# A change to a kernel

A Trainium2 kernel in Tile. Each change is traced through the code before it is run; then its result is given, and at the end why.

## The inputs

From the reference program:

~~~python
D_MODEL = 1024
BATCH = 1
SEQ = 2048
DEPTH = 1
MIX_WIDTH = D_MODEL
SB_WIDTH = D_MODEL // 2
SB_HEADS = 8
SB_HEAD_DIM = SB_WIDTH // SB_HEADS
POOL_WIDTH = MIX_WIDTH - SB_WIDTH
POOL_WINDOWS = (2, 4, 8, 16)
POOL_GROUPS = len(POOL_WINDOWS)
POOL_GROUP_DIM = POOL_WIDTH // POOL_GROUPS
IN_WIDTH = 3 * SB_WIDTH + POOL_WIDTH
D_FF = -(-8 * D_MODEL // (3 * 256)) * 256
Q_BLOCK = 128
N_MOD = 6
EPS = 1e-6
kernel_name = "hybrid_stickbreak_pool_block"
_drawn_inputs = setup_inputs
def setup_inputs(seed: int = 0) -> dict:
    key = jax.random.key(seed)
    ks = jax.random.split(key, 16)
    f32 = jnp.float32
    def nrm(k, shape, fan_in):
        return jax.random.normal(k, shape, f32) * fan_in ** -0.5
    def gain(k):
        return 1.0 + 0.05 * jax.random.normal(k, (DEPTH, D_MODEL), f32)
    return {
        "x": jax.random.normal(ks[0], (BATCH, SEQ, D_MODEL), f32),
        "c": jax.random.normal(ks[1], (BATCH, D_MODEL), f32),
        "w_cond": nrm(ks[2], (DEPTH, D_MODEL, N_MOD * D_MODEL), D_MODEL),
        "b_cond": 0.01 * jax.random.normal(ks[3], (DEPTH, N_MOD * D_MODEL), f32),
        "g_mix_pre": gain(ks[4]),
        "g_mix_post": gain(ks[5]),
        "w_in": nrm(ks[6], (DEPTH, D_MODEL, IN_WIDTH), D_MODEL),
        "w_pool": nrm(ks[7], (DEPTH, POOL_GROUPS, POOL_GROUP_DIM, POOL_GROUP_DIM), POOL_GROUP_DIM),
        "pool_scale": 1.0 + 0.1 * jax.random.normal(ks[8], (DEPTH, POOL_WIDTH), f32),
        "w_out": nrm(ks[9], (DEPTH, MIX_WIDTH, D_MODEL), MIX_WIDTH),
        "g_ffn_pre": gain(ks[10]),
        "g_ffn_post": gain(ks[11]),
        "w_gate": nrm(ks[12], (DEPTH, D_MODEL, D_FF), D_MODEL),
        "w_up": nrm(ks[13], (DEPTH, D_MODEL, D_FF), D_MODEL),
        "w_down": nrm(ks[14], (DEPTH, D_FF, D_MODEL), D_FF),
    }
def setup_inputs(seed=0):
    import zlib
    import numpy as np
    out = dict(_drawn_inputs(seed))
    spreads = {}
    factors = {'b_cond': 3.724}
    for name, (base, spread) in spreads.items():
        noise = np.random.default_rng([zlib.crc32(name.encode()), seed]).standard_normal(out[name].shape)
        drawn = base * np.exp(spread * noise) if base else spread * noise
        out[name] = __import__('jax').numpy.asarray(drawn.astype(out[name].dtype))
    for name, factor in factors.items():
        out[name] = (out[name] * factor).astype(out[name].dtype)
    return out
~~~

## The kernel

This version passes the check below. Parts that the changes do not touch are left out, as marked.

~~~python
import itertools
from contextlib import ExitStack
import concourse.bass as bass
import concourse.tile as tile
from concourse import mybir
from concourse.masks import make_identity
from concourse._compat import with_exitstack
F32 = mybir.dt.float32
F32R = mybir.dt.float32r
AF = mybir.ActivationFunctionType
ALU = mybir.AluOpType
ET = mybir.EngineType
PSUM = bass.MemoryType.PSUM
DRAM = bass.MemoryType.DRAM
P = 128
S = 2048
D = 1024
KC = D // P
HK = KC // 2
# ... lines 20 to 23 left out
DFF = 2816
NF = DFF // P
TB = 512
NTB = S // TB
NT = S // P
# ... lines 29 to 35 left out
RB = PAIRS - 1
# ... lines 37 to 39 left out
def block_kernel(ctx, tc, x, c, w_cond, b_cond, g_mix_pre, g_mix_post, w_in, w_pool,
# ... lines 41 to 43 left out
    of = out[0]
    w_cond, w_in, w_out = w_cond[0], w_in[0], w_out[0]
    w_gate, w_up, w_down = w_gate[0], w_up[0], w_down[0]
    w_pool = w_pool[0]
    def raw(ap):
        return ap.bitcast(F32)
    def split(hi, lo, src, low=nc.vector):
        nc.scalar.copy(hi, src)
        low.tensor_tensor(lo, src, raw(hi), ALU.subtract)
    def rows(w):
        return w.rearrange("(kc p) n -> p kc n", p=P)
    def mm3(ps, terms, first=True, last=True):
        n = len(terms)
        for i, ((lh, ll), (rh, rl)) in enumerate(terms):
            nc.tensor.matmul(ps, lh, rh, start=first and i == 0, stop=False)
            nc.tensor.matmul(ps, lh, rl, start=False, stop=False)
            nc.tensor.matmul(ps, ll, rh, start=False, stop=last and i == n - 1)
    def open_pool(stack, name, bufs=1, side=None):
        kw = {"side": side} if side else {}
        return stack.enter_context(tc.tile_pool(name=name, bufs=bufs, reuse_waits="tile", **kw))
    dram = ctx.enter_context(tc.tile_pool(name="dram", bufs=1, space=DRAM))
    const = ctx.enter_context(tc.tile_pool(name="const", bufs=1))
    def dt(name, shape):
        return dram.tile(shape, F32, tag=name, name=name)
    qd = [[dt(f"qd{i}_{tb}", [2, P, TB]) for tb in range(NTB)] for i in range(4)]
    kd = [[dt(f"kd{i}_{tb}", [2, P, TB]) for tb in range(NTB)] for i in range(4)]
    vd = [dt(f"vd{i}", [TB, HEADS, P]) for i in range(NTB)]
    mtd = [dt(f"mtd{i}", [KC, P, TB]) for i in range(NTB)]
    mld = [dt(f"mld{i}", [HK, P, TB]) for i in range(NTB)]
    x1d = [dt(f"x1d{i}", [P, D]) for i in range(NT)]
# ... lines 74 to 80 stand in the diff
    gfd = dt("gfd", [P, D])
    ident = const.tile([P, P], F32, tag="ident", name="ident")
    make_identity(nc, ident)
    mhalf = const.tile([P, 1], F32, tag="mhalf", name="mhalf")
    nc.vector.memset(mhalf, -0.5)
    sumsq = const.tile([P, 2 * KC], F32, tag="sumsq", name="sumsq")
    mods = {n: const.tile([P, KC], F32, tag=n, name=n) for n in ("af", "bf")}
    mods["bm"], mods["am"] = sumsq[:, 0:KC], sumsq[:, KC:]
    def lay_out(pool, tags, pad):
        for tag, bufs, words in tags:
# ... lines 91 to 97 stand in the diff
        v = pool.tile([P, 1], F32, tag="rs_v", bufs=2, name=f"{name}_v")
        nc.vector.tensor_scalar(v, ss, 1.0 / D, EPS, ALU.mult, ALU.add)
        r = pool.tile([P, 1], F32, tag="rs_r", bufs=4, name=f"{name}_r")
        nc.gpsimd.tensor_tensor(r, v, mhalf, ALU.pow)
        return r
    def modulated_t(pool, new_ps, xs, a, b, name):
        for half in range(2):
            pt = new_ps(f"{name}_pt{half}")
# ... lines 106 to 112 stand in the diff
                    nc.scalar.activation(h32[:, j, :], pt[:, j * P:(j + 1) * P], AF.Identity,
                                         bias=b[:, kc:kc + 1], scale=a[:, kc:kc + 1])
                else:
                    nc.vector.tensor_scalar(h32[:, j, :], pt[:, j * P:(j + 1) * P],
                                            a[:, kc:kc + 1], b[:, kc:kc + 1], ALU.mult, ALU.add)
            yield slice(4 * half, 4 * half + 4), h32
    ph1 = ExitStack()
    order = ExitStack()
    order.enter_context(tc.manual_schedule(engines={ET.PE, ET.Activation, ET.DVE, ET.Pool}))
    psp = ctx.enter_context(tc.tile_pool(name="ps1", bufs=2, space=PSUM, reuse_waits="tile"))
    c1 = open_pool(ph1, "c1")
# ... lines 124 to 131 left out
    def bank_cycle(*tags):
        tags = itertools.cycle(tags)
        return lambda name: psum(next(tags), 1, name)
# ... lines 135 to 174 left out
        ps = t_ps(f"cp{part}")
# ... lines 176 to 182 left out
        hi, lo = (tokp.tile([P, D], F32R, tag=tag, name=f"gs{part}{tag}") for tag in ("xt", "xs"))
# ... lines 184 to 186 left out
        for _ in range(5):
            yield
        for half in range(2):
# ... lines 190 to 225 left out
        for _ in range(1 if part in (2, 5) else 6):
            yield
        if part in (2, 5):
# ... lines 229 to 235 left out
        for part in (2, 3, 4, 5):
# ... lines 237 to 243 left out
        for _ in end:
            yield
    def normed_rows(tb, j, xs=None):
# ... lines 247 to 250 left out
            xs = tokp.tile([P, D], F32, tag="xs", name=f"xs{tb}_{j}")
# ... lines 252 to 264 left out
    def tokens(tb, k, cols=slice(0, TB)):
# ... lines 266 to 271 left out
        ht[tb] = (pool.tile([P, KC, TB], F32R, tag="hi", name=f"hth{tb}"),
                  pool.tile([P, KC, TB], F32R, tag="lo", name=f"htl{tb}"))
    def put_tokens(tb, j, xs):
        hi, lo = ht[tb]
        cols = slice(j * P, (j + 1) * P)
        for kcs, h32 in modulated_t(tokp, t_ps, xs, mods["am"], mods["bm"], f"x{tb}_{j}"):
# ... lines 278 to 289 left out
        xs = normed_rows(tb, 0)
# ... lines 291 to 296 left out
        pool, tag, bufs = (tokp, "e", 2) if tb < 2 else (wst, "e", 1)
        both = pool.tile([P, 2, TB], F32R, tag=tag, bufs=bufs, name=f"{name}_{tb}")
# ... lines 299 to 312 left out
        def take():
            if m is None:
                nc.scalar.copy(u[:, 16:], ps)
            else:
                nc.scalar.mul(u[:, 16:], ps, 1.0 / win)
                nc.scalar.copy(m, ps)
            if tb == 2:
                nc.scalar.mul(u[:, 0:16], halo[g], 1.0 / win)
            else:
                nc.gpsimd.tensor_copy(u[:, 0:16], halo[g])
            nc.gpsimd.tensor_copy(halo[g], u[:, TB:TB + 16])
        yield take
        prev, step, ahead, n = u, 1, 1, 0
# ... lines 326 to 365 left out
    def chunk_load(chunk, th, pair=None, w32=None):
        kind, m = chunk
        nm = f"w{kind}{m}_{th}"
        if w32 is None:
            w32 = wst.tile([P, KC, P], F32, tag="w32", name=f"{nm}_32")
# ... lines 371 to 374 left out
        return [wsp.tile([P, KC, P], F32R, tag=f"w{n}", name=f"{nm}_{n}") for n in "hl"]
# ... lines 376 to 378 left out
    def chunk_lo(c, part, eng=nc.gpsimd):
        ks = slice(2 * part, 2 * part + 2)
        eng.tensor_tensor(c[2][:, ks, :], c[0][:, ks, :], raw(c[1][:, ks, :]), ALU.subtract)
    def chunk_split(c, part, eng=nc.gpsimd):
# ... lines 383 to 385 left out
        loaded = dict(enumerate(loaded))
        todo = {}
# ... lines 388 to 392 left out
        for at in sorted(at for at in todo if at < 0):
# ... lines 394 to 420 left out
        kind, m = chunk
# ... lines 422 to 450 left out
        done = [0] * len(sides)
        for n, _ in enumerate(main):
# ... lines 453 to 456 left out
        for ops, _, _ in sides:
# ... lines 458 to 461 left out
    early = [hb.tile([P, 4, D], F32, tag=tag, name=f"early_{tag}") for tag in ("hi", "lo")]
# ... lines 463 to 465 left out
    turned = hc.tile([P, KC, TB], F32, tag="hi", name="turned")
    wcs = hc.tile([P, 4, 2, TB], F32, tag="lo", name="wcs")
    loaded = []
# ... lines 469 to 472 left out
    halves = [slice(half * TB, (half + 1) * TB) for half in range(2)]
# ... lines 474 to 478 left out
    ready = [row_load(0, j) for j in range(4)]
# ... lines 480 to 499 left out
        for half in range(2):
# ... lines 501 to 509 left out
    def columns(ps, src, first=0, by=None, start=None):
        by = ones[0:src.shape[0], 0:1] if by is None else by
# ... lines 512 to 516 left out
        both, rest = (t.rearrange("p (m k) -> p m k", m=2)[:, :, ks] for t in (sumsq, colv[:, 0:2 * KC]))
# ... lines 518 to 522 left out
    def modulate(tb, kc, src, lows=()):
        hi, lo = tokens(tb, kc)
        a, b = mods["am"][:, kc:kc + 1], mods["bm"][:, kc:kc + 1]
        h32 = tokp.tile([P, TB], F32, tag="h32", bufs=4, name=f"h{tb}_{kc}")
        nc.scalar.activation(hi, src, AF.Identity, bias=b, scale=a)
# ... lines 528 to 531 left out
        for low in lows:
# ... lines 533 to 549 left out
        ps = first_ps[n, tb]
        for some in parts:
# ... lines 552 to 569 left out
    loaded.append(chunk_load(chunks[2], 0, [tokp.tile([P, KC, P], F32R, tag="xs", name=f"third{n}") for n in "hl"], new_acc(1).rearrange("p (k n) -> p k n", k=KC)))
    late_pieces = [piece_load(1, kc) for kc in range(KC)]
    ht[1] = [hb.tile([P, 2, HK, TB], F32R, tag="hi", name="ht1a")]
# ... lines 573 to 578 left out
    for part in range(2):
# ... lines 580 to 607 left out
        for some in blocks:
# ... lines 609 to 623 left out
    ps1 = psum("w0", 1, "am_columns1")
# ... lines 625 to 630 left out
    columns(ps1, acc, start=False)
# ... lines 632 to 640 left out
    loaded.append(chunk_load(chunks[3], 0, [tokp.tile([P, KC, P], F32R, tag="xt", name=f"fourth{n}") for n in "hl"]))
    loaded.append(chunk_load(chunks[4], 0, ()))
    load_ahead()
    ht[1].append(hc.tile([P, 2, HK, TB], F32R, tag="lo", name="ht1b"))
# ... lines 645 to 662 left out
    spare = hc.tile([P, 4, D], F32, tag="hi", name="spare")
    bias_load(2)
    rest = rest_of_cond()
# ... lines 666 to 681 left out
        for _ in rest:
# ... lines 683 to 705 left out
            wp.append([pool.tile([P, P], F32R, tag=f"wp{n}{g}", bufs=1, name=f"wp{n}{g}") for n in "hl"])
# ... lines 707 to 713 left out
        w32 = hc.tile([P, KC, TB], F32, tag="hi", name="wo32")
        parts = hc.tile([P, 2, 4, TB], F32R, tag="lo", name="wo_parts")
        jobs = [(k, half) for k in (4, 5, 6, 7, 0, 1, 2, 3) for half in range(2)]
        def load(i):
            k, half = jobs[i]
            nc.sync.dma_start(w32[:, i % KC], w_out[k * P:(k + 1) * P, half * TB:(half + 1) * TB])
# ... lines 720 to 725 left out
        for _ in range(6):
# ... lines 727 to 747 left out
        for part in range(4):
# ... lines 749 to 824 left out
        wh = att.tile([P, TB], F32R, tag="wth", bufs=4, name=f"wth{nm}")
        wl = att.tile([P, TB], F32R, tag="wtl", bufs=4, name=f"wtl{nm}")
# ... lines 827 to 831 left out
        first = sc == tb and b == 0
# ... lines 833 to 870 left out
    for _ in range(START // 2):
        next(fill)
    taken = START // 2
    begin = psum("z2", 1, "begin")
    nc.vector.memset(begin, 0.0)
    nc.vector.tensor_copy(begin[:, TB - P:], ident)
    z_ps, t_ps, av_ps, mm_only = bank_cycle(*('z0', 'z1')), bank_cycle(*('w0', 'w1', 'a1')), bank_cycle(*('a0',)), bank_cycle(*('mm',))
    steps = [(u, i) for u in units for i in range(4)]
    def wo_load():
        nonlocal wo_next
# ... lines 881 to 889 stand in the diff
            m32, parts = wst.tile([P, KC, P], F32, tag="w32", name=f"m32_{T}"), (slice(0, KC),)
        else:
            if not m32s:
                m32s.append(op0.tile([P, KC, P], F32, tag="w32", name="m32"))
            m32, parts = m32s[0], (slice(0, HK), slice(HK, KC))
        if T in SEQUENCE[:2]:
            if not l32s:
                both = wst.tile([P, 2, TB], F32R, tag="e", bufs=1, name="l32s")
                l32s.extend(raw(both[:, n]).rearrange("p (k t) -> p k t", k=HK) for n in range(2))
            l32 = l32s.pop(0)
# ... lines 900 to 909 left out
        mh = wsp.tile([P, KC, P], F32R, tag="wh", name=f"mh_{T}")
        ml = wsp.tile([P, KC, P], F32R, tag="wl", name=f"ml_{T}")
        for half in range(2):
# ... lines 913 to 915 left out
    def mix_products(T, mh, ml):
        pss = []
        for nh in range(2):
            cs2 = slice(nh * TB, (nh + 1) * TB)
            pss.append(f_ps(f"mix{T}_{nh}"))
            for k in range(KC):
                mm3(pss[nh], [((mh[:, k, :], ml[:, k, :]), (wo[k][0][:, cs2], wo[k][1][:, cs2]))],
                    first=k == 0, last=k == KC - 1)
# ... lines 924 to 936 left out
    waiting = []
    spent = 0.0
    for n in range(len(steps) + OFF):
        late_values = len(waiting) > LAG and waiting[0][0][1] == waiting[0][0][2] and waiting[0][1] == 0
        if len(waiting) > LAG and not late_values:
            values_step(*waiting.pop(0))
# ... lines 943 to 953 left out
        if late_values:
            values_step(*waiting.pop(0))
# ... lines 956 to 962 left out
        for pool, here in ((hb, not wo and taken >= HB_FREE), (ha, len(wo) == 4 and fill is None)):
            if here:
                hi, lo = (pool.tile([P, 4, D], F32R, tag=tag, name=f"wo_{pool.name}{tag}")
# ... lines 966 to 984 left out
    order.close()
    ph1.close()
    ring = open_pool(ctx, "ring", bufs=RB)
    SBT = S // 2
    NTS = SBT // P
    HF = NF // 2
    used = [0]
    def operand(name):
        used[0] += 1
        pool = fx if fx is not None and used[0] % (RB + 1) == 0 else ring
        return [pool.tile([P, TB], F32R, tag=f"w{n}", bufs=1 if pool is fx else RB, name=f"{name}_{n}") for n in "hl"]
# ... lines 996 to 1007 stand in the diff
    gm = op.tile([P, D], F32, tag="gm", bufs=1, name="gm")
    nc.sync.dma_start(gm, gmd)
    def after_mix(T):
        pss = mixed.pop(T)
        if T == SEQUENCE[-1]:
# ... lines 1013 to 1018 left out
        halves = [slice(nh * TB, (nh + 1) * TB) for nh in range(2)]
# ... lines 1020 to 1030 left out
    def ffn_rows(T, xt, x1):
        s2 = op.tile([P, 1], F32, tag="s2", name=f"s2_{T}")
        nc.scalar.activation(xt, x1, AF.Square, accum_out=s2)
        r2 = rstd_of(op, s2, f"fr{T}")
        if T != SEQUENCE[-1]:
            nc.vector.tensor_scalar_mul(xt, x1, r2)
            return xt
        def scale():
            xs = ft("gf", f"x1s{T}", (P, D))
            nc.vector.tensor_scalar_mul(xs[:, 0:TB], x1[:, 0:TB], r2)
            nc.scalar.mul(xs[:, TB:], x1[:, TB:], r2)
            return xs
        return scale
# ... lines 1044 to 1079 stand in the diff
        turn_back = sb == 1 and j == 0
        def load():
            if kind == "g":
                w32 = ring.tile([P, 2, KC, P], F32, tag="w32", bufs=1, name=f"{name}_32")
                w32 = [w32[:, i] for i in range(2)]
            else:
                w32 = [ft(f"w32{i}", f"{name}_32{i}", (P, KC, P)) for i in range(2)]
            for i, f in enumerate((j, j + HF)):
                (nc.scalar if turn_back else nc.sync).dma_start(w32[i], rows(src)[:, :, f * P:(f + 1) * P])
            st["a11"], st["a12"], st["s1"], st["a22"] = quarters(w32)
        def s3():
            st["s3"] = ft("sr", f"{name}_s3")
            nc.gpsimd.tensor_tensor(st["s3"], st["a11"], st["s1"], ALU.subtract)
        def s1():
            nc.gpsimd.tensor_tensor(st["s1"], st["s1"], st["a22"], ALU.add)
        def s2():
            st["s2"] = ft("sr", f"{name}_s2")
            nc.gpsimd.tensor_tensor(st["s2"], st["s1"], st["a11"], ALU.subtract)
        def s4():
# ... lines 1099 to 1141 stand in the diff
            s = ss[i, tb] = ft("s", f"s{sb}_{j}_{i}{tb}")
            nc.vector.tensor_tensor(s, ps, rest, ALU.add)
            nc.scalar.activation(s, s, AF.Silu)
        def keep(n, s):
            nc.sync.dma_start(ga[sb][n][:, j, :], s)
        def take_up(i, tb, ps, rest):
            s = ss[i, tb]
            u = ft("cu", f"cu{sb}_{j}_{i}{tb}")
            nc.vector.tensor_tensor(u, ps, rest, ALU.add)
            nc.gpsimd.tensor_tensor(s, s, u, ALU.mult)
            if (i, tb) != (0, 1):
                keep({(0, 0): "a11", (1, 1): "a22", (1, 0): "a12"}[i, tb], s)
                return
            a11, a12, a22 = ss[0, 0], ss[1, 0], ss[1, 1]
            s3, s2, s4 = (ft("gs", f"g{n}{sb}_{j}") for n in ("s3", "s2", "s4"))
            def sums():
                for n, t, x, y, op in (("s3", s3, a11, s, ALU.subtract), ("s1", s, s, a22, ALU.add),
                                       ("s2", s2, s, a11, ALU.subtract), ("s4", s4, a12, s2, ALU.subtract)):
                    nc.gpsimd.tensor_tensor(t, x, y, op)
                    keep(n, t)
                    yield
            if j == HF - 1:
                slow.append(sums())
                return
# ... lines 1166 to 1177 stand in the diff
            eng.tensor_tensor(t, x, y, op)
            yield n, t
    def down_sums(j):
        st = []
        def load():
            for i, n0 in ((j, 0), (j, TB), (j + HF, 0), (j + HF, TB)):
                st.append(ft("tr", f"wd{i}_{n0}"))
                nc.sync.dma_start(st[-1], w_down[i * P:(i + 1) * P, n0:n0 + TB])
            st.append(combine(nc.gpsimd, *st))
        def one():
            n, t = next(st[4])
            nc.sync.dma_start(td[n][:, j, :], t)
        return [load] + [one] * 4
    def raw_tokens(tags, sb, i):
        r = []
        for n, tag in enumerate(tags):
            t = ft(tag, f"hs{sb}_{i}_{n}", (P, HK, P))
            half, k = n % 2, n // 2 * HK
# ... lines 1196 to 1249 stand in the diff
    def down(sb, dn):
        st = {}
        slots = ["s"] * 4 + ["u2", "u2", "u3", "u3"]
        wd_rows = w_down.rearrange("(i j p) n -> i p j n", p=P, i=2)
        quads = []
        def start():
            st["gf"] = gf = ft("gf", f"gf{sb}", (P, D))
            nc.sync.dma_start(gf, gfd)
            st["ss"] = sumsq.rearrange("p (r h) -> p r h", h=2)
            for n in ("v", "u"):
                st[n] = [ft(slots.pop(0), f"y{sb}_{n}{i}") for i in range(HK)]
        def add_block(ps, i, j, g, w):
            cols = slice(i * P, (i + 1) * P)
            mm3(ps, [((g[0][:, cols], g[1][:, cols]), w)], first=j == 0, last=j == HF - 1)
        def phase(n, a, b, parts, held=0):
            if b[0] == "b":
                src = wd_rows[b[1] == "2"][:, :, (b[2] == "2") * TB:][:, :, 0:TB]
            else:
                src = td[b]
            ph = {}
            QF = 3 if n == "p1" else 4
            def chunk(j):
# ... lines 1272 to 1276 left out
                        t = ring.tile([P, 4, TB], F32, tag="w32", bufs=1, name=f"g{name}")
# ... lines 1278 to 1283 left out
                def load_w():
                    ph["w", j] = t = ft("tr", f"w{name}")
                    nc.sync.dma_start(t, src[:, j, :])
                def split_gw():
                    pairs = []
                    for kind, s in (("g", ph["gq", j // QF][j % QF // 2][:, j % QF % 2, :]), ("w", ph["w", j])):
                        pair = operand(f"{kind}{name}")
                        split(*pair, s)
                        pairs.append(pair)
# ... lines 1293 to 1299 stand in the diff
                if j % QF == 0:
                    s.ahead.append((5, load_g))
                s.ahead.append((5, load_w))
                if j == HF - 1:
                    s.take = [(1 + m + (i if n == "p3" and m < 2 else 2 * i), lambda i=i, f=f: f(i, ph["ps"][i]))
                              for i in range(HK) for m, f in enumerate(parts)]
                return s
            def held_load():
                for kind, rows_of in (("g", ga[sb][a]), ("w", src)):
                    ph[kind] = t = dn().tile([P, held, TB], F32, tag=f"{kind}k", bufs=1, name=f"{kind}k{sb}{n}")
                    nc.sync.dma_start(t, rows_of[:, HF - held:, :])
            def held_chunk(j):
                def split_gw():
                    ph[j] = [[dn().tile([P, TB], F32R, tag=f"{kind}k{l}", bufs=held, name=f"{kind}{sb}{n}_{j}{l}") for l in "hl"]
# ... lines 1314 to 1323 left out
            if held:
                def tail(i):
                    def mm():
                        for j in range(HF - held, HF):
                            add_block(ph["ps"][i], i, j, *ph[j])
                    total, weigh, bank, other = parts
                    if i == HK - 1:
                        after = [(i, total), (i - 1, bank), (i, weigh), (i - 1, other), (i, bank), (i, other)]
                    else:
                        after = [(i - 1, other)] * (i > 0) + [(i, total)] + [(i - 1, bank)] * (i > 0) + [(i, weigh)]
# ... lines 1334 to 1340 left out
        def half_done(t, row, half, junk, eng=nc.gpsimd):
            square(t, row, half, junk)
            eng.tensor_tensor(t, t, st["gf"][:, half * TB:(half + 1) * TB], ALU.mult)
# ... lines 1344 to 1358 left out
        def store(row, half, src, queue):
            T = sb * NTS + row
            queue.dma_start(of[T * P:(T + 1) * P, half * TB:(half + 1) * TB], src)
        def last_finish(row, half, t, src, cut, queue=nc.sync):
# ... lines 1363 to 1369 left out
        def finish(row, c):
            r = st["ss"][:, row, 0:1]
            T = sb * NTS + row
# ... lines 1373 to 1423 left out
        def last_parts(kind, half, row):
# ... lines 1425 to 1431 left out
                nc.vector.tensor_tensor(ps, ps, st["gf"][:, half * TB:(half + 1) * TB], ALU.mult)
            def bank(i, ps):
# ... lines 1434 to 1444 left out
        for n, a, b, parts in (
                ("p1", "a11", "b11", [p1]),
                ("p2", "a12", "b21", [p2, lambda i, ps: first_half_done(i, ps)]),
                ("p6", "s2", "t2", [p6]),
                ("p7", "s3", "t3", [p7]),
                ("p5", "s1", "t1", [p6, p5, p5_done]),
                ("p4", "a22", "t4", p4_parts),
                ("p3", "s4", "b22", p3_parts)):
            r += phase(n, a, b, parts, HELD if sb and n == "p3" else 0)
        r[0].ahead.append((0, start))
# ... lines 1455 to 1481 stand in the diff
            ahead.setdefault(max(n - k, -1), []).append(do)
    split_to = 0
    def split_up_to(n):
        nonlocal split_to
        while split_to < len(steps) and sum(s.pairs for s in steps[n:split_to + 1]) <= PAIRS:
            steps[split_to].split()
            split_to += 1
            if split_to == 4 and n == 0:
                add_last_x(*last_rows)
# ... lines 1491 to 1501 stand in the diff
                last_x.append(m32s[0].rearrange("p k t -> p (k t)"))
                nc.sync.dma_start(last_x[0], xf[T * P:(T + 1) * P, :])
# ... lines 1504 to 1509 stand in the diff
                if tag == "w320":
# ... lines 1511 to 1518 stand in the diff
        if len(late) > 1:
            put_h2(*late.pop(0))
# ... lines 1521 to 1534 stand in the diff
    def next_side():
        nonlocal side
# ... lines 1537 to 1543 stand in the diff
            do()
        s.ps = s.mm()
# ... lines 1546 to 1557 stand in the diff
        for k, do in s.take:
            takes.setdefault(n + k, []).append(do)
    for n in sorted(takes):
        for do in takes[n]:
            do()
    order2.close()
    dnst.close()
_INS = ["x", "c", "w_cond", "b_cond", "g_mix_pre", "g_mix_post", "w_in", "w_pool", "pool_scale",
        "w_out", "g_ffn_pre", "g_ffn_post", "w_gate", "w_up", "w_down"]
# ... lines 1567 to 1582 left out
~~~

## The check

Each version is built for the chip and then run in the instruction-level simulator with its race detector on. The run must end, and the outputs must be finite and agree with the reference within bounds. A version can fail by a data race, a semaphore race, a deadlock, NaN or inf, wrong values, a read of memory that it has not written, or a refusal by the build. The simulator fills memory that was never written with NaN and refuses most reads of bytes that still belong to an earlier tile. Tile gives a tile its slot at its first write; tiles of one tag take their slots in the order in which the code first writes them, while other ready work may be reordered; a deadlock over slots is found when the kernel is built.

## Change 1, to the kernel above

~~~diff
--- before.py
+++ after.py
@@ -74,7 +74,8 @@
     h2d = [dt(f"h2d{i}", [P, KC, P]) for i in range(NT)]
     ga = [{n: dt(f"ga{sb}{n}", [P, NF // 2, TB]) for n in ("a11", "a12", "s1", "s2", "s3", "s4", "a22")} for sb in range(2)]
     f0d = [dt(f"f0d{i}", [P, TB]) for i in range(NT // 2)]
-    lated = {n: [dt(f"late{n}{i}", [P, 4, P]) for i in range(4)] for n in ("t1", "t4")}
+    lated = [dt(f"late{i}", [P, 4, P]) for i in range(4)]
+    pd = [dt(f"pd{sb}", [P, NF // 2, 4, TB]) for sb in range(2)]
     td = {n: dt(f"td{n}", [P, NF // 2, TB]) for n in ("t1", "t2", "t3", "t4")}
     wod = [dt(f"wod{k}", [2, P, D]) for k in range(KC)]
     gmd = dt("gmd", [P, D])
@@ -91,7 +92,7 @@
             pool.tile([P, words], F32, tag=tag, bufs=bufs, name=f"first_{tag}")
         pool.tile([P, pad], F32, tag="pad", bufs=1, name="pad")
     lay_out(const, (), 48)
-    fx = None
+    fx = op = None
     def ft(tag, name, shape=(P, TB)):
         return fx.tile(list(shape), F32, tag=tag, bufs=FT[tag], name=name)
     def rstd_of(pool, ss, name):
@@ -106,7 +107,7 @@
             for j in range(4):
                 kc = 4 * half + j
                 nc.tensor.transpose(pt[:, j * P:(j + 1) * P], xs[:, kc * P:(kc + 1) * P], ident)
-            h32 = ft("tr", f"{name}_h{half}", (P, 4, P)) if pool is fx else pool.tile([P, 4, P], F32, tag="h32", bufs=4, name=f"{name}_h{half}")
+            h32 = ft("tr", f"{name}_h{half}", (P, 4, P)) if pool is fx else pool.tile([P, 4, P], F32, tag="h32", bufs=8 if pool is op else 4, name=f"{name}_h{half}")
             for j in range(4):
                 kc = 4 * half + j
                 if half:
@@ -881,9 +882,13 @@
         for l in range(2):
             nc.sync.dma_start(raw(wo[wo_next][l]), wod[wo_next][l])
         wo_next += 1
-    SEQUENCE = [sb * NT // 2 + half * 4 + i for sb in range(2) for i in range(4) for half in range(2)]
+    SEQUENCE = [0, 1, 8, 9, 2, 10, 3, 11, 4, 12, 5, 13, 6, 14, 7, 15]
     mixed = {}
-    f_ps = bank_cycle("mm", "z0", "z1", "z2", "w0", "w1", "a0", "a1")
+    BANKS = ("mm", "z0", "z1", "z2", "w0", "w1", "a0", "a1")
+    def banks(*order):
+        return bank_cycle(*(BANKS[i] for i in order))
+    f_ps = banks(*range(8))
+    low_ps = None
     def mix_load(T):
         tb, cols = T // 4, slice((T % 4) * P, (T % 4 + 1) * P)
         if T in SEQUENCE[:2]:
@@ -996,12 +1001,54 @@
     def new_ops(pool, sb, names):
         return {n: (pool.tile([P, HK, TB], F32R, tag=f"{n}h", bufs=1, name=f"{n}h{sb}"),
                     pool.tile([P, HK, TB], F32R, tag=f"{n}l", bufs=1, name=f"{n}l{sb}")) for n in names}
-    EARLY = ("b11", "b21", "t2", "t3")
-    LATE = ("t1", "t4", "b22")
-    def put(ops, n, cols, src, low=nc.vector):
-        split(ops[n][0][:, :, cols], ops[n][1][:, :, cols], src, low)
+    MAIN = ("t2", "t3", "t1", "t4", "b22")
+    def split_by_bank(hi, lo, src):
+        if low_ps is None:
+            return split(hi, lo, src)
+        nc.scalar.copy(hi, src)
+        n = 1
+        for d in src.shape[1:]:
+            n *= d
+        both = low_ps("rounded")[:, 0:n]
+        if len(src.shape) == 3:
+            both = both.rearrange("p (a b) -> p a b", a=src.shape[1])
+        nc.scalar.copy(both, raw(hi))
+        nc.vector.tensor_tensor(lo, src, both, ALU.subtract)
+    def put(pair, cols, src, by=split):
+        by(*(t[:, :, cols] for t in pair), src)
+    def inner_tiles(p, pool, *names):
+        r = {}
+        for n in names:
+            if n == "y22":
+                t = pool.tile([P, 2, 2, TB], F32R, tag=n, bufs=1, name=f"{n}{p}")
+                r[n] = (t[:, 0], t[:, 1])
+            else:
+                r[n] = tuple(pool.tile([P, HK, TB], F32R, tag=f"{n}{l}", bufs=1, name=f"{n}{p}{l}") for l in "hl")
+        return r
+    def inner_sums(y, i, low, high, by):
+        cols = slice(i * P, (i + 1) * P)
+        put(y["ya"], cols, low, by)
+        yield
+        put(y["y22"], cols, high[:, 2:4], by)
+        yield
+        (x11, x21), (x12, x22) = ((t[:, 0:2], t[:, 2:4]) for t in (low, high))
+        nc.vector.tensor_tensor(x11, x12, x11, ALU.subtract)
+        nc.gpsimd.tensor_tensor(x12, x22, x12, ALU.subtract)
+        yield
+        nc.gpsimd.tensor_tensor(x22, x22, x11, ALU.subtract)
+        nc.gpsimd.tensor_tensor(x21, x21, x22, ALU.subtract)
+        yield
+        yield
+        put(y["v32"], cols, high, by)
+        yield
+        put(y["v14"], cols, low, by)
+        yield
+    def pair_of(pool, tag, name):
+        return tuple(pool.tile([P, HK, TB], F32R, tag=f"{tag}{l}", bufs=1, name=f"{name}{l}") for l in "hl")
     h2st, b22st = ExitStack(), ExitStack()
-    ops = new_ops(open_pool(h2st, "ops0"), 0, EARLY)
+    ops, ys, opools = {}, {}, {}
+    opools["0"] = open_pool(h2st, "ops0")
+    ys["p1"] = inner_tiles("p1", opools["0"], "ya", "v14", "v32", "y22")
     op2st = ExitStack()
     op = open_pool(op2st, "op2", bufs=2)
     op0 = open_pool(op2st, "op0")
@@ -1044,36 +1091,99 @@
     def add_last_x(xt, x1):
         nc.vector.tensor_tensor(x1, x1, xt, ALU.add)
         nc.sync.dma_start(x1d[SEQUENCE[-1]], x1)
-    held_rows = {}
+    held_rows, waiting_sums = {}, []
     def put_h2(T, xs, pool=None):
-        i, second = T % NTS % HK, T % NTS >= HK
-        cols = slice(i * P, (i + 1) * P)
-        for kcs, h32 in modulated_t(pool or op, f_ps, xs, mods["af"], mods["bf"], f"f{T}"):
+        for ready in waiting_sums:
+            for _ in ready:
+                pass
+        waiting_sums.clear()
+        i = T % NTS
+        for kcs, h32 in modulated_t(pool or op, low_ps or f_ps, xs, mods["af"], mods["bf"], f"f{T}"):
             nc.sync.dma_start(h2d[T][:, kcs, :], h32)
-            if T >= NTS:
-                continue
-            low_k = kcs.start == 0
-            if not second:
-                n = "b11" if low_k else "b21"
-                put(ops, n, cols, h32)
-                held_rows[n] = h32
-            elif low_k:
-                held_rows["b12"] = h32
-            else:
-                t3, t2 = held_rows["b12"], held_rows["b11"]
-                nc.vector.tensor_tensor(t3, h32, t3, ALU.subtract)
-                put(ops, "t3", cols, t3)
-                nc.vector.tensor_tensor(t2, t3, t2, ALU.add)
-                put(ops, "t2", cols, t2)
-                for n, t in (("t1", h32), ("t4", held_rows["b21"])):
-                    nc.gpsimd.tensor_tensor(t, t, t2, ALU.subtract)
-                    nc.sync.dma_start(lated[n][i], t)
+            if i < HK and kcs.start == 0:
+                if T < NTS:
+                    held_rows[i] = h32
+                else:
+                    waiting_sums.append(inner_sums(ys["p1"], i, held_rows[i], h32, split))
     steps = []
     class Step:
         def __init__(self, pairs, split, mm, take=()):
             self.pairs, self.split, self.mm, self.take, self.ahead = pairs, split, mm, list(take), []
     def quarters(w32):
         return [w32[i][:, k:k + HK, :].rearrange("p k n -> p (k n)") for i in (0, 1) for k in (0, HK)]
+    def rows_of(src, k0, f):
+        return rows(src)[:, k0:k0 + HK, f * P:(f + 1) * P]
+    def inner(q, j):
+        p = f"p{q + 1}"
+        name = f"{p}_{j}"
+        st = {}
+        def load():
+            m = HF * q + j
+            if m == 0 or m != 1 and (2 * HF - 1 - m) % 3 == 2:
+                w = ring.tile([P, 2, KC, P], F32, tag="w32", bufs=1, name=f"{name}_32").rearrange("p i k n -> p (i k n)")
+                st["g"], st["u"] = w[:, 0:TB], w[:, TB:2 * TB]
+                if m == 0:
+                    st["s12"], st["s34"] = w[:, 2 * TB:3 * TB], w[:, 3 * TB:]
+            else:
+                w = ft(f"w32{int(m == 1 or (2 * HF - 1 - m) % 3 == 0)}", f"{name}_32", (P, 2, TB))
+                st["g"], st["u"] = w[:, 0], w[:, 1]
+            for n, src in (("g", w_gate), ("u", w_up)):
+                nc.sync.dma_start(st[n].rearrange("p (k n) -> p k n", k=HK), rows_of(src, q * HK, j))
+        half = TB // 2
+        one, two = slice(0, half), slice(half, TB)
+        def sum_tile(n):
+            if n not in st:
+                st[n] = ft("sr", f"{name}_{n}")
+            return st[n]
+        def s12():
+            t, g, u = sum_tile("s12"), st["g"], st["u"]
+            nc.gpsimd.tensor_tensor(t[:, one], u[:, one], u[:, two], ALU.add)
+            nc.gpsimd.tensor_tensor(t[:, two], t[:, one], g[:, one], ALU.subtract)
+        def s34():
+            t, g, u = sum_tile("s34"), st["g"], st["u"]
+            nc.gpsimd.tensor_tensor(t[:, one], g[:, one], u[:, one], ALU.subtract)
+            nc.gpsimd.tensor_tensor(t[:, two], g[:, two], st["s12"][:, two], ALU.subtract)
+        def step(w, part, v, vpart, bank, after, split_first=True):
+            def split_w():
+                if split_first:
+                    pair = operand(f"{name}_{w}")
+                    cols = two if w == "u" else slice(0, TB)
+                    split_by_bank(*(t[:, cols] for t in pair), st[w][:, cols])
+                    st[w + "r"] = [x.rearrange("p (k n) -> p k n", k=HK) for x in pair]
+            def mm():
+                st[bank] = (e_ps if bank in "de" else p_ps)(f"{bank}{name}")
+                (wh, wl), (th, tl) = st[w + "r"], ys[p][v]
+                mm3(st[bank], [((wh[:, 2 * part + k, :], wl[:, 2 * part + k, :]), (th[:, 2 * vpart + k, :], tl[:, 2 * vpart + k, :]))
+                               for k in range(2)])
+            return Step(1, split_w, mm, [(1, do) for do in after])
+        def keep(kind, sb, t):
+            nc.sync.dma_start(pd[sb][:, j, 2 * q + kind, :], t)
+        def done(kind, sb, ps, rest):
+            t = ft("s", f"{name}_c{kind}{sb}")
+            nc.vector.tensor_tensor(t, ps, rest, ALU.add)
+            keep(kind, sb, t)
+        def take_p1():
+            st["p1"] = ft("p1", f"p1{name}")
+            nc.scalar.copy(st["p1"], st["a"])
+        def take_p5():
+            st["u4"] = ft("gf" if q else "u4", f"u4{name}", (P, (1 + q) * TB))[:, 0:TB]
+            nc.scalar.copy(st["u4"], st["e"])
+        def take_p6():
+            st["u2"] = ft("u2", f"u2{name}")
+            nc.vector.tensor_tensor(st["u2"], st["f"], st["p1"], ALU.add)
+            nc.gpsimd.tensor_tensor(st["u4"], st["u4"], st["u2"], ALU.add)
+        def take_p7():
+            st["u3"] = ft("u3", f"u3{name}")
+            nc.vector.tensor_tensor(st["u3"], st["h"], st["u2"], ALU.add)
+        r = [step("g", 0, "ya", 0, "a", [take_p1]),
+             step("s12", 0, "v14", 0, "e", [take_p5]),
+             step("s12", 1, "v32", 1, "f", [take_p6], False),
+             step("g", 1, "ya", 1, "b", [lambda: done(0, 0, st["b"], st["p1"])], False),
+             step("s34", 0, "v32", 0, "h", [take_p7, lambda: done(1, 1, st["e"], st["u3"])]),
+             step("u", 1, "v14", 1, "i", [lambda: done(1, 0, st["i"], st["u3"])]),
+             step("s34", 1, "y22", 0, "d", [lambda: done(0, 1, st["d"], st["u4"])], False)]
+        r[0].ahead = [(9, load), (5, s12), (4, s34)]
+        return r
     def matrix(kind, src, sb, j, take):
         name = f"{kind}{sb}_{j}"
         st = {}
@@ -1099,43 +1209,57 @@
             st["s4"] = ft("sr", f"{name}_s4")
             nc.gpsimd.tensor_tensor(st["s4"], st["a12"], st["s2"], ALU.subtract)
         def plus(tag, ps, rest):
-            t = ft("tr" if turn_back else tag, f"{tag}{name}")
+            t = ft("tr" if turn_back else "gs" if tag == "u4" and kind == "u" and sb == j == 0 else tag, f"{tag}{name}")
             nc.vector.tensor_tensor(t, ps, rest, ALU.add)
             return t
-        def take_p1(ps):
-            st["p1"] = ft("tr" if turn_back else "cu" if sb == j == 0 and kind == "u" else "p1", f"p1{name}")
-            nc.scalar.copy(st["p1"], ps)
+        def first_two():
+            return (px[sb, j][:, n + int(kind == "u")] for n in (0, 2))
         def take_p6(ps):
-            st["u2"] = plus("u2", ps, st["p1"])
+            st["u2"] = plus("u2", ps, next(first_two()))
         def take_p7(ps):
             st["u3"] = plus("u3", ps, st["u2"])
         def take_p5(ps):
             take(1, 1, ps, st["u3"])
             st["u4"] = plus("u4", ps, st["u2"])
-        def step(w, t, after):
+        def step(w, t, after, late=1):
             def split_w():
                 h, l = operand(f"{name}_{w}")
-                split(h, l, st[w])
+                (split if turn_back else split_by_bank)(h, l, st[w])
                 st[w + "r"] = [x.rearrange("p (k n) -> p k n", k=HK) for x in (h, l)]
             def mm():
-                st["ps"] = ps = f_ps(f"{t}_{name}")
+                st["ps", w] = ps = g_ps(f"{t}_{name}")
                 (wh, wl), (th, tl) = st[w + "r"], ops[t]
                 mm3(ps, [((wh[:, k, :], wl[:, k, :]), (th[:, k, :], tl[:, k, :])) for k in range(HK)])
                 return ps
             s = Step(1, split_w, mm)
-            s.take = [(1, lambda: after(s.ps))]
+            s.take = [(late, lambda: after(st["ps", w]))]
             return s
-        r = [step("a11", "b11", take_p1),
-             step("a12", "b21", lambda ps: take(0, 0, ps, st["p1"])),
-             step("s2", "t2", take_p6),
+        r = [step("s2", "t2", take_p6),
              step("s3", "t3", take_p7),
              step("s1", "t1", take_p5),
-             step("a22", "t4", lambda ps: take(1, 0, ps, st["u3"])),
+             step("a22", "t4", lambda ps: take(1, 0, ps, st["u3"]), 4 if turn_back else 1),
              step("s4", "b22", lambda ps: take(0, 1, ps, st["u4"]))]
-        short = 3 if turn_back and kind == "g" else 5
-        r[0].ahead = [(5 if short == 3 else 8, load), (short, s3), (short, s1),
-                      (short - 1, s2), (-4 if sb == j == 0 else 1, s4)]
+        r[0].take.append((2 if turn_back else 1, lambda: take(0, 0, *first_two())))
+        if turn_back:
+            r.insert(0, r.pop(3))
+            r[0].ahead = [(5, load), (3, s3), (3, s1), (2, s2), (1, s4)] if kind == "g" else [(7, load), (5, s3), (5, s1), (4, s2), (3, s4)]
+        elif sb == j == 0:
+            r[0].ahead = [(12, load), (9, s3), (9, s1), (8, s2), (6, s4)] if kind == "g" else [(9, load), (5, s3), (5, s1), (5, s2), (4, s4)]
+        elif sb == 0 and j == 1 and kind == "g":
+            r[0].ahead = [(7, load), (6, s3), (6, s1), (5, s2), (4, s4)]
+        else:
+            r[0].ahead = [(11, load), (9, s3), (9, s1), (8, s2), (7, s4)]
         return r
+    px = {}
+    def first_products_load(sb, j):
+        if sb:
+            t = opools["1"].tile([P, 4, TB], F32, tag="px", bufs=2, name=f"px1_{j}")
+        elif j == 0:
+            t = opools["0"].tile([P, 4, TB], F32, tag="y22", bufs=1, name="px0_0")
+        else:
+            t = opools["0b"].tile([P, 4, TB], F32, tag=("v32l", "v32h")[j % 2], bufs=1, name=f"px0_{j}")
+        px[sb, j] = t
+        nc.sync.dma_start(t, pd[sb][:, j])
     def gate_up(sb, j):
         ss = {}
         def take_gate(i, tb, ps, rest):
@@ -1166,12 +1290,8 @@
             for _ in sums():
                 pass
         g, u = matrix("g", w_gate, sb, j, take_gate), matrix("u", w_up, sb, j, take_up)
-        r = g[:2] + u[:2] + g[2:4] + u[2:4] + g[4:] + u[4:] if sb == j == 0 else g + u
-        if sb == 0 and j > 0:
-            for i, at in [(j - 1, {HF - 2: 7, HF - 1: 1}.get(j, 10))] + [(j, 9)] * (j == HF - 1):
-                for n, op in zip((8, 5, 4, 2, 0), down_sums(i)):
-                    r[at].ahead.append((n, op))
-        return r
+        g[0].ahead.insert(0, (6, lambda: first_products_load(sb, j)))
+        return g[:3] + u[:3] + g[3:] + u[3:] if sb == j == 0 else g + u
     def combine(eng, b11, b12, b21, b22):
         for n, t, x, y, op in (("t3", b12, b22, b12, ALU.subtract), ("t2", b11, b12, b11, ALU.add),
                                ("t1", b22, b22, b11, ALU.subtract), ("t4", b21, b21, b11, ALU.subtract)):
@@ -1196,54 +1316,76 @@
             nc.sync.dma_start(t, h2d[sb * NTS + half * HK + i][:, k:k + HK, :])
             r.append(t)
         return r
-    def late_operands():
-        slots = ["tr"] * 4 + ["gs"] * 3 + ["u4"] + ["s"] * 4
-        todo = [(n, i) for n in ("b22", "t1", "t4") for i in range(HK)]
-        loaded = []
-        def load():
-            if len(loaded) < len(todo):
-                n, i = todo[len(loaded)]
-                t = ft(slots[len(loaded) % len(slots)], f"{n}{i}_raw", (P, HK, P))
-                nc.sync.dma_start(t, lated[n][i] if n in lated else h2d[HK + i][:, HK:KC, :])
-                loaded.append(t)
-        def puts():
-            def b22(low, *cols):
-                for i in cols:
-                    hi, lo = (t[:, :, i * P:(i + 1) * P] for t in ops["b22"])
-                    if low:
-                        nc.vector.tensor_tensor(lo, loaded[i], raw(hi), ALU.subtract)
-                    else:
-                        nc.scalar.copy(hi, loaded[i])
-            b22(False, *range(HK))
+    def second_operands():
+        def load(i):
+            r = []
+            for T, tag in ((i, "gs"), (NTS + i, "cu")):
+                r.append(ft(tag, f"y{T}_raw", (P, HK, P)))
+                nc.sync.dma_start(r[-1], h2d[T][:, HK:KC, :])
+            return r
+        yield
+        yield
+        yield
+        nxt = load(0)
+        put_h2(*late.pop(0), fx)
+        yield
+        yield
+        yield
+        ys["p2"] = inner_tiles("p2", opools["0r"], "ya")
+        ys["p2"].update(inner_tiles("p2", opools["0b"], "v14", "v32", "y22"))
+        yield
+        for i in range(HK):
+            now, nxt = nxt, load(i + 1) if i + 1 < HK else None
             yield
-            b22(True, 0, 1)
-            yield
-            yield
-            for n in ("t1", "t4"):
-                for m in range(HK):
-                    put(ops, n, slice(m * P, (m + 1) * P), loaded[todo.index((n, m))])
+            for _ in inner_sums(ys["p2"], i, *now, split_by_bank):
                 yield
-                if n == "t1":
-                    b22(True, 2, 3)
+                yield
+    def main_operands():
+        for n, tag in (("t2", "ya"), ("t3", "v14"), ("t1", "v32")):
+            ops[n] = pair_of(opools["0"], tag, n)
+        tags = ["gs"] * 3 + ["u4"]
+        raw = raw_tokens(tags, 0, 0)
+        yield
+        yield
+        yield
+        for i in range(HK):
+            cols = slice(i * P, (i + 1) * P)
+            for n, t in combine(nc.gpsimd, *raw):
+                yield
+                if n == "t4":
+                    nc.sync.dma_start(lated[i], t)
+                else:
+                    put(ops[n], cols, t, split_by_bank)
+                yield
+            if i + 1 < HK:
+                raw = raw_tokens(tags, 0, i + 1)
+                for _ in range(3):
                     yield
-            yield
-            put_h2(*late.pop(0), fx)
-            yield
-        for _ in slots:
-            load()
-        return puts
+    def rest_operands():
+        ops["b22"] = pair_of(opools["0r"], "ya", "b22")
+        ops["t4"] = pair_of(opools["0b"], "v14", "t4")
+        loaded = {}
+        for n, tags in (("b22", ("gs", "gs", "gs", "gf")), ("t4", ["tr"] * 4)):
+            for i, tag in enumerate(tags):
+                t = loaded[n, i] = ft(tag, f"{n}{i}_raw", (P, HK, P))
+                nc.sync.dma_start(t, lated[i] if n == "t4" else h2d[HK + i][:, HK:KC, :])
+        yield
+        yield
+        for n in ("b22", "t4"):
+            for i in range(HK):
+                put(ops[n], slice(i * P, (i + 1) * P), loaded[n, i])
+                if i % 2:
+                    yield
     def token_operands():
         raw = raw_tokens(["sr"] * 4, 1, 0)
         yield
         for i in range(HK):
             cols = slice(i * P, (i + 1) * P)
-            b11, b12, b21, b22 = raw
-            for n, t in (("b11", b11), ("b21", b21), ("b22", b22)):
-                put(ops, n, cols, t)
-                yield
+            put(ops["b22"], cols, raw[3])
+            yield
             for n, t in combine(nc.gpsimd, *raw):
                 yield
-                put(ops, n, cols, t)
+                put(ops[n], cols, t)
             if i + 1 < HK:
                 raw = raw_tokens(["sr"] * 4, 1, i + 1)
                 yield
@@ -1293,7 +1435,7 @@
                     ph[j] = pairs
                 def mm():
                     if j == 0:
-                        ph["ps"] = [f_ps(f"dn{sb}{n}_{i}") for i in range(HK)]
+                        ph["ps"] = [d_ps[sb](f"dn{sb}{n}_{i}") for i in range(HK)]
                     for i in range(HK):
                         add_block(ph["ps"][i], i, j, *ph[j])
                 s = Step(2, split_gw, mm)
@@ -1455,27 +1597,48 @@
         return r
     dnst = ExitStack()
     pools = {}
+    p_ps, e_ps = banks(2, 3, 0, 1), banks(4, 5)
+    g_ps = banks(4, 2, 3, 0, 1, 5)
+    d_ps = banks(6, 7, 3, 0, 1, 5, 4, 2), banks(4, 2, 1, 5, 6, 7, 3, 0)
     def halves():
         def switch():
             nonlocal ops, h2st
             h2st.close()
             b22st.close()
             h2st = ExitStack()
-            ops = new_ops(open_pool(h2st, "ops1"), 1, EARLY + LATE)
+            opools["1"] = open_pool(h2st, "ops1")
+            ops = new_ops(opools["1"], 1, MAIN)
         def last():
             h2st.close()
             pools[1] = open_pool(dnst, "dn1")
-        r = []
+        def back(first):
+            nonlocal g_ps, low_ps
+            g_ps, low_ps = (banks(1, 5, 4, 2, 6), None) if first else (banks(7, 3, 0, 1, 5, 6), banks(4, 2))
+        r, at, left = [], {}, []
+        for q in range(2):
+            at[second_operands if q == 0 else main_operands] = len(r)
+            for j in range(HF):
+                s = inner(q, j)
+                r += s[:1] + left + s[1:6]
+                left = s[6:]
+        at[rest_operands] = len(r) - 2
+        for i in range(HF):
+            for n, op in zip((0, 4, 6, 8, 10), down_sums(i)):
+                r[16 + 12 * i + n].ahead.append((0, op))
         for sb in range(2):
             for j in range(HF):
-                r += gate_up(sb, j)
+                s = gate_up(sb, j)
+                if sb and j < 2:
+                    s[0].ahead.append((0 if j == 0 else 5, lambda j=j: back(j == 0)))
+                r += s[:1] + left + s[1:]
+                left = []
             d = down(sb, lambda sb=sb: pools[sb])
             d[0].ahead.insert(0, (0, last if sb else switch))
             if sb == 0:
-                ops1_at = len(r) + 1
+                at[token_operands] = len(r) + 1
             r += d
-        return r, ops1_at
-    steps, ops1_at = halves()
+        return r, {n: f for f, n in at.items()}, at[rest_operands] + 14
+    steps, sides, DENSE = halves()
     ahead = {}
     for n, s in enumerate(steps):
         for k, do in s.ahead:
@@ -1491,11 +1654,11 @@
     late, last_x = [], []
     def produce(T):
         nonlocal fx, split_to
+        if T == SEQUENCE[-2]:
+            ahead[-1].pop(0)()
         if T == SEQUENCE[-1]:
-            ahead[-1].pop(0)()
-            while split_to < 2:
-                steps[split_to].split()
-                split_to += 1
+            steps[0].split()
+            split_to = 1
         if T not in mixed:
             parts = mix_split(*mix_add(*mix_load(T)))
             if T == SEQUENCE[-1]:
@@ -1504,6 +1667,8 @@
             for _ in mix_products(*parts):
                 pass
         if T == SEQUENCE[-1]:
+            for _ in range(2):
+                ahead[-1].pop(0)()
             hts.close()
             fx = open_pool(ctx, "fx", side="right")
             for tag, bufs in FT.items():
@@ -1511,8 +1676,8 @@
                     for l in "hl":
                         fx.tile([P, TB], F32R, tag=f"w{l}", bufs=1, name=f"first_w{l}")
                 fx.tile([P, D if tag in ("gf", "w320", "w321") else TB], F32, tag=tag, bufs=bufs, name=f"first_{tag}")
-            ahead[-1].pop(3)()
-            ops.update(new_ops(open_pool(b22st, "opsr", side="right"), 0, LATE[2:]))
+            ahead[-1].pop(0)()
+            opools["0r"] = open_pool(b22st, "opsr", side="right")
     for n, T in enumerate(SEQUENCE[:-1]):
         late.append((T, ffn_rows(T, *after_mix(T))))
         produce(SEQUENCE[n + 1])
@@ -1521,14 +1686,14 @@
     order2 = ExitStack()
     order2.enter_context(tc.manual_schedule(engines={ET.PE, ET.Activation, ET.DVE, ET.Pool}))
     last_rows, last_scale = after_mix(SEQUENCE[-1]), []
+    low_ps = banks(6, 7)
     def end_of_rows(n):
         if n == 0:
             put_h2(*late.pop(0))
-        if n == 1:
+        if n == 2:
             late.append((SEQUENCE[-1], last_scale[0]()))
             op2st.close()
-            ops.update(new_ops(open_pool(h2st, "ops0b"), 0, LATE[:2]))
-    sides = {0: late_operands(), ops1_at: token_operands}
+            opools["0b"] = open_pool(h2st, "ops0b")
     takes, side, slow = {}, None, []
     for do in ahead.pop(-1):
         do()
@@ -1537,7 +1702,7 @@
         if slow:
             if next(slow[0], 0) == 0:
                 slow.pop()
-        elif side is not None and (n < HF or n % 2) and next(side, 0) == 0:
+        elif side is not None and (n < DENSE or n % 2) and next(side, 0) == 0:
             side = None
     for n, s in enumerate(steps):
         for do in ahead.get(n, []):
@@ -1546,12 +1711,11 @@
         end_of_rows(n)
         split_up_to(n)
         if n in sides:
+            for _ in side or ():
+                pass
             side = sides[n]()
         if n == 0:
-            next(side)
             last_scale.append(ffn_rows(SEQUENCE[-1], *last_rows))
-        if n == 2:
-            next_side()
         for do in takes.pop(n, []):
             do()
         next_side()
~~~

### Trace

1. Diff, in order.
 - DRAM: `lated` shrinks to four tiles; new `pd[sb]`, [128, 11, 4, 512].
 - `op` gets an early binding; tag `h32` has 8 slots when `pool is op`.
 - `SEQUENCE` reordered; `banks`, `f_ps`, `low_ps` over eight one-slot bank tags.
 - New `split_by_bank`, `inner_tiles`, `inner_sums`, `pair_of`; tags `ya`, `v14`, `v32`, `y22` in `opools`.
 - `put_h2` now queues `inner_sums` for pairs (T, T+8).
 - New `inner(q, j)`: fx tags `w320/1`, `sr`, `p1`, `u4`/`gf`, `u2`, `u3`, `s`; banks a to i.
 - `matrix` keeps five products; `px` reloads two from `pd`.
 - Side generators `second_operands`, `main_operands`, `rest_operands`.
 - `halves`, `DENSE`, `produce`, `end_of_rows` and the main loop rewired.

2. Is the inner algebra right? With A11, A12 = g halves, A21, A22 = u halves, `s12` holds S1=A21+A22 and S2=S1-A11; `s34` holds A11-A21 and A12-S2. `inner_sums` leaves T1 in x11, T3 in x12, T2 in x22 and B21-T2 (minus T4) in x21. The steps are P1, P5, P6, P2, P7, -P4, P3. U2=P1+P6, U3=U2+P7 and U4=P5+U2 give C11=P1+P2, C22=U3+P5, C21=U3-P4, C12=U4+P3. `keep(kind, sb, t)` stores slot `2*q + kind`, and `first_two` reads `n + int(kind == "u")` for n in (0, 2). Writer and reader agree.

3. Does step "u" read unwritten bytes? `cols = two if w == "u"` fills elements 256..511; its matmuls use `2 * part + k` with part 1, chunks 2 and 3 of 128, exactly those bytes. Closed.

4. Can the eight `h32` slots run out? T=0 takes slots 0,1; T=1 takes 2,3; T=8 takes 4,5; T=9 takes 6,7. Slot 0 is held as `held_rows[0]`. The pair (0,8) drains from `waiting_sums` at the start of T=9, so slot 0 is free. Pair (1,9) drains at the start of T=2, before T=10 wants slots. Closed.

5. Legality of `split_by_bank`: ACT writes fp32 to PSUM, DVE reads one PSUM input and one SBUF input. The Trainium skill's PSUM page permits both ("may take at most one tensor input from PSUM"). GpSimd touches SBUF only in the new lines. Closed.

6. Banks of the inner steps: `e_ps` alternates 4 and 5, so e sits on 4 and d on 5. e is read until the takes one step after h; the next e is three steps after that h (i, next a, d come between). p_ps rotates over four banks, each read one step later. No bank is rewritten before its reader is issued.

7. Main loop order. The old line positions give, per n: `ahead`, `s.ps = s.mm()`, `end_of_rows`, `split_up_to`, `sides`, then `takes.pop(n, [])`, then `next_side()`. The engines PE, ACT, DVE and Pool are under `manual_schedule`, so this is their queue order. The printed `n < DENSE` makes `next_side` advance the side once per step until `at[rest_operands] + 14`.

8. Step numbers at the end of the inner part. The first j adds six steps, the other 21 add seven: L = 6 + 147 = 153. Last j of q=1: a at 146, previous d at 147, e 148, f 149, b 150, h 151, i 152. Its own d is `left`, and `s[:1] + left + s[1:]` places the first gate step at 153 and d at 154. d's take, `done(0, 1, st["d"], st["u4"])`, runs at 155.

9. Which slot holds that u4? `ft("gf" if q else "u4", ...)` with q=1: tag `gf`, first written by `take_p5` at 149, last read on DVE at 155. The previous u4 is read at 148, so the tag serves these with a single slot.

10. What else takes `gf` there? `rest_operands` starts at `len(r) - 2` = 151. Its first advance allocates `("b22", ("gs", "gs", "gs", "gf"))` and issues the DMA into each. So the fourth b22 raw tile takes `gf` next after the last u4, and its DMA must await the u4 release at 155.

11. When is it consumed? The advances are: 151 to the first yield, 152 to the second, 153 puts columns 0 and 1 (`if i % 2: yield`), 154 puts columns 2 and 3. `slow` is still empty, since it fills only at gate_up j=10. So `put(ops["b22"], ..., loaded["b22", 3])` is issued at 154: ACT copies from `gf`, then DVE subtracts.

12. Does anything free the slot sooner? Cycle: DVE subtract at 154 waits for the ACT copy; that waits for the DMA; the DMA waits for the slot; the slot waits for the DVE add of `done(0, 1)` at 155, behind that subtract in DVE order. The add of d cannot move ahead under the manual schedule. Only a second `gf` slot would open this. `FT` is not printed; the tag is 4 KiB wide, and its other users (`x1s`, the down `gf`, the q=1 u4) each need one tile at a time, all consistent with one buffer.

13. Other reuses by `rest_operands`. `ya` of p2 is last read at step b (150), and b22 is first put at 153. `v14` of p2 is last read at 152, and t4 is first put at 155. Both are ordered. `gs` was last used by the finished `main_operands`. These close, unlike `gf`.

14. `px` reuse: `px0_0` takes `y22` of p1, dead since q=0; later ones take `v32l/h` of p2, last read at 151 or earlier, 8 KiB each way. Closed.

15. Weighing: algebra, banks and operand slots hold. The `gf` slot gives a wait cycle between DVE, ACT and the DMA on every schedule if its count is one, which the printed uses suggest; the build should find it. The remaining doubt is the unprinted `FT`.

Verdict before the run: it deadlocks (chance of passing: 24 in 100).

### Result

The version deadlocked.

~~~text
DeadlockException: Deadlock detected!
Tile b223_raw_15757 (needed by I-15758, InstDMACopy from kernel.py::1371) is waiting for a slot of tag 'gf' of pool 'fx' (bufs=1); all of that tag's slots are held by u4p2_10_15713.
Tile g0_1_32_15891 (needed by I-15892, InstDMACopy from kernel.py::1198) is waiting for a slot of tag 'w32' of pool 'ring' (bufs=1); all of that tag's slots are held by g0_0_32_15571.
Tile u0_1_321_15924 (needed by I-15926, InstDMACopy from kernel.py::1198) is waiting for a slot of tag 'w321' of pool 'fx' (bufs=1); all of that tag's slots are held by u0_0_321_15687.
Tile u0_2_320_16190 (needed by I-16192, InstDMACopy from kernel.py::1198) is waiting for a slot of tag 'w320' of pool 'fx' (bufs=1); all of that tag's slots are held by u0_1_320_15923.
Tile px0_3_16451 (needed by I-16452, InstDMACopy from kernel.py::1262) is waiting for a slot of tag 'v32h' of pool 'ops0b' (bufs=1); all of that tag's slots are held by px0_1_15918.
Tile px0_4_16714 (needed by I-16715, InstDMACopy from kernel.py::1262) is waiting for a slot of tag 'v32l' of pool 'ops0b' (bufs=1); all of that tag's slots are held by px0_2_16188.
Tile w0p1_0_18570 (needed by I-18571, InstDMACopy from kernel.py::1428) is waiting for a slot of tag 'tr' of pool 'fx' (bufs=4); all of that tag's slots are held by t40_raw_15759, t41_raw_15761, t42_raw_15763, t43_raw_15765.
Tile t1_u0_0_15954 (needed by I-15955, InstMatmult from kernel.py::58) is waiting for a slot of tag 'w1' of pool 'ps1' (bufs=1); all of that tag's slots are held by dp2_10_15818.
If the tiles on a line above must be live at the same time, raise bufs= for their tag or give some of them another tag.
  line 1743, in kernel: with tile.TileContext(nc) as tc:
~~~

## Trying a fix

Step 12 already found this: b223_raw waits for the only `gf` slot, held by u4p2_10, whose last read at 155 stands behind the put at 154. A repair needs another slot: `u4` is idle after `main_operands` (about step 120) until the gate's `take_p5` at 157.

~~~diff
--- before.py
+++ after.py
@@ -1366,5 +1366,5 @@
         ops["t4"] = pair_of(opools["0b"], "v14", "t4")
         loaded = {}
-        for n, tags in (("b22", ("gs", "gs", "gs", "gf")), ("t4", ["tr"] * 4)):
+        for n, tags in (("b22", ("gs", "gs", "gs", "u4")), ("t4", ["tr"] * 4)):
             for i, tag in enumerate(tags):
                 t = loaded[n, i] = ft(tag, f"{n}{i}_raw", (P, HK, P))
~~~

The DMA now waits only for the last raw tile of `main_operands`, long consumed. The put at 154 frees `u4` before `take_p5` of the first gate matrix writes it at 157; the first up matrix uses `gs` instead. Shape and tag width already served `main_operands`, so no space is added. The other lines of the message look like followers of the blocked queue, but a later fault in the rewired second half could have been hidden. Chance of passing: 82 in 100.

The patched version passed the check.

The run confirms that moving the fourth raw tile to `u4` removes the deadlock and that no later fault was hidden in the check; the patched version was not run on a chip. The patch cures the fault and adds no wait behind a later reader. The `u4` slot it borrows is idle there, so it gives up nothing that the printed lines show. The try's sentence "A repair needs another slot" is too strong: starting `rest_operands` two steps later would put the fourth tile's consumer at 156, after the read at 155, with the tag left at `gf`. That repair is untested.

## Why change 1 failed

The deciding rule comes from the message (one slot, its holder) and from the code: under `manual_schedule`, DVE reads queued later cannot pass earlier ones, so where a tile's last reader is on DVE, it must be queued before any DVE instruction that needs the next tile in its slot. Before the change `late_operands` took its raw tiles from `tr`, `gs`, `u4` and `s`, never from `gf`, so no side load waited on that slot.

On a chip. The build stops while the instructions are being ordered, so no program exists and nothing reaches a chip.

The trace in hindsight. The forecast was right. Steps 8 to 12 decided it, naming the tile, tag and holder that the message prints, and the cycle behind them, which it does not print. Their step numbers recount correctly: 153, 151, 149, 154 and 155.

Step 12 is false in one sentence: "Only a second `gf` slot would open this". The patched version passes with the slot count of `gf` unchanged, because the raw tile goes to another tag.

Step 6 is false: "the next e is three steps after that h". The order is h, i, a, d, e, so it is four; the bank conclusion stands.

Step 14 is false: `y22` of p1 "dead since q=0". The carried-over d of q=0 is step 77, inside q=1, and reads it there. The `px0_0` load is attached at 153 − 6 = 147, so that reuse still closes.

Steps 9 and 12 rested on the unprinted `FT` for a single `gf` slot; the message settles it with bufs=1. Step 7's loop order is printed in full: `do()` and `s.ps = s.mm()` in the kernel fit between two hunks of the diff.

To carry over. When a side generator loads into a tag that a main sequence also uses, compare the step that issues the old tile's last reader, including one carried into the next group, with the step that issues the new tile's first consumer. Under a manual schedule, a consumer of the new tile closes a cycle if it is queued, on the same engine, before the last reader of the tile whose slot the new one must take. With more slots, all of that tag's slots must be held by such older tiles; the comparison is the same for each.
